# A change to a kernel

A Trainium2 kernel in Tile. Each change is traced through the code before it is run; then its result is given, and at the end why.

## The inputs

From the reference program:

~~~python
D_MODEL = 1024
BATCH = 1
SEQ = 2048
DEPTH = 2
GRID_W = 64
CTX_LEN = 256
N_MIXERS = 4
Q_BLOCK = 128
ROPE_BASE = 10000.0
EPS = 1e-6
F32 = jnp.float32
MLA_HEADS = 16
MLA_Q_RANK = 384
MLA_KV_RANK = 256
MLA_NOPE = 64
MLA_ROPE = 32
MLA_V = 64
MLA_WIDTH = MLA_HEADS * MLA_V
GLA_HEADS = 4
GLA_DK = D_MODEL // 2
GLA_DV = D_MODEL
GLA_GATE_RANK = 16
GLA_GATE_NORM = 16.0
GLA_CHUNK = 64
GQA_HEADS = 16
GQA_KV_HEADS = 4
GQA_HEAD_DIM = 64
GQA_WIDTH = GQA_HEADS * GQA_HEAD_DIM
SSD_INNER = 2 * D_MODEL
SSD_HEAD_DIM = 64
SSD_HEADS = SSD_INNER // SSD_HEAD_DIM
SSD_GROUPS = 4
SSD_STATE = 128
SSD_CONV = 5
SSD_CHUNK = 64
SSD_XBC = SSD_INNER + 2 * SSD_GROUPS * SSD_STATE
kernel_name = "hybrid_prefix_dit_mla_gla_gqa_ssd"
~~~

The reference program's inputs, by name, type and shape:

~~~text
x: float32 [1, 2048, 1024]
c: float32 [1, 1024]
ctx: float32 [1, 256, 1024]
c_ctx: float32 [1024]
ada_w: float32 [2, 1024, 3072]
ada_b: float32 [2, 3072]
norm_g: float32 [2, 1024]
final_g: float32 [1024]
mla_w_in: float32 [1, 1024, 1696]
mla_q_norm: float32 [1, 384]
mla_w_uq: float32 [1, 384, 1536]
mla_kv_norm: float32 [1, 256]
mla_w_ukv: float32 [1, 256, 2048]
mla_w_out: float32 [1, 1024, 1024]
gla_w_in: float32 [1, 1024, 3104]
gla_w_gf: float32 [1, 16, 512]
gla_b_gf: float32 [1, 512]
gla_w_gb: float32 [1, 16, 512]
gla_b_gb: float32 [1, 512]
gla_o_norm: float32 [1, 256]
gla_w_out: float32 [1, 1024, 1024]
gqa_w_in: float32 [0, 1024, 2560]
gqa_q_norm: float32 [0, 64]
gqa_k_norm: float32 [0, 64]
gqa_w_out: float32 [0, 1024, 1024]
ssd_w_in: float32 [0, 1024, 5184]
ssd_conv_w: float32 [0, 5, 3072]
ssd_conv_b: float32 [0, 3072]
ssd_dt_bias_f: float32 [0, 32]
ssd_dt_bias_b: float32 [0, 32]
ssd_a_log_f: float32 [0, 32]
ssd_a_log_b: float32 [0, 32]
ssd_d: float32 [0, 32]
ssd_norm: float32 [0, 2048]
ssd_w_out: float32 [0, 2048, 1024]
~~~

## The kernel

This version passes the check below. Parts that the changes do not touch are left out, as marked.

~~~python
import math
from contextlib import ExitStack
import numpy as np
import concourse.bass as bass
import concourse.tile as tile
from concourse import mybir
from concourse._compat import with_exitstack
F32 = mybir.dt.float32
F32R = mybir.dt.float32r
BF16 = mybir.dt.bfloat16
AF = mybir.ActivationFunctionType
ALU = mybir.AluOpType
AX = mybir.AxisListType
PSUM = bass.MemoryType.PSUM
DRAM = bass.MemoryType.DRAM
P = 128
D = 1024
# ... lines 18 to 20 left out
KT = D // P
# ... lines 22 to 29 left out
class K:
# ... lines 31 to 33 left out
    def hi(self, eng, out, in_):
        nc = self.nc
        if eng == "a":
            return nc.scalar.copy(out, in_)
        if eng == "p":
            return nc.gpsimd.tensor_scalar(out, in_, 1.0, 1.0, op0=ALU.mult, op1=ALU.mult)
        return nc.vector.tensor_copy(out, in_)
    def lo(self, eng, out, in_, h):
        e = self.nc.gpsimd if eng == "p" else self.nc.vector
        return e.tensor_tensor(out, in_, h.bitcast(F32), op=ALU.subtract)
    def mm3(self, ps, terms):
        nc = self.nc
        n = len(terms)
        for i, (ah, al, bh, bl) in enumerate(terms):
# ... lines 48 to 50 left out
def modulation_block(k, layer, nb, w, wp, ps, pt, gT, shT, ng, I, sel, condT, gates, gbc_d, bufs, tag="mod_s", bias=None):
# ... lines 52 to 58 left out
        bias = wp.tile([2, 512], F32, name="mod_b", tag="mod_b", bufs=bufs)
# ... lines 60 to 63 left out
    bank = pt if callable(pt) else lambda pt=pt: pt
    if callable(pt):
        yield
    if nb < 4:
        pt = bank()
        for kk in range(4):
            nc.tensor.matmul(pt[:, 2 * kk:2 * kk + 2], m[:, kk * P:kk * P + P], sel[:, 0:2 * P:P], start=True, stop=True)
        k0 = (nb % 2) * 4
        dst = (shT if nb < 2 else gT)[:, k0:k0 + 4, :]
        src = pt[:, :8].rearrange("p (k c) -> p k c", c=2)
        if nb < 2:
            nc.vector.tensor_copy(dst, src)
        else:
            nc.vector.tensor_scalar(dst, src, 1.0, None, op0=ALU.add)
            nc.vector.tensor_tensor(dst, dst, ng[:, k0:k0 + 4].unsqueeze(2).to_broadcast([P, 4, 2]), op=ALU.mult)
    else:
        for j in range(gates):
            pt = bank()
            nc.tensor.matmul(pt, sel[:, j * P:j * P + P], m, start=True, stop=True)
            gs = wp.tile([P, 512], F32, name="mod_g", tag="mod_g", bufs=1)
            nc.scalar.copy(gs, pt)
# ... lines 85 to 88 left out
        w = wp.tile([P, 4, 512], F32, name="mod_w", tag="mod_w") if dst is None else dst[:, 4 * hf:4 * hf + 4]
# ... lines 90 to 92 left out
def rstd_col(k, pool, ss, n, mhalf):
    nc = k.nc
    v = pool.tile([P, 1], F32, name="rs_v", tag="rs_v")
    nc.vector.tensor_scalar(v, ss, 1.0 / n, EPS, op0=ALU.mult, op1=ALU.add)
# ... lines 97 to 99 left out
def body(ctx, tc, I, out, stop=99, dbg=None):
    nc = tc.nc
    k = K(tc)
    k.I = I
    def pool(name, bufs=2, side="left", space=None):
# ... lines 105 to 164 left out
    def w_in(dst, c0, n, ws, kt):
        nc.sync.dma_start(ws[:, :n], I["mla_w_in"][kt * P:kt * P + P, c0:c0 + n])
        def parts():
            k.hi("a" if c0 == 0 else "p", dst[0][:, kt, :], ws[:, :n])
            k.lo("p" if c0 == 0 and kt % 2 else "v", dst[1][:, kt, :], ws[:, :n], dst[0][:, kt, :])
        return parts
    with pool("p1", 2) as sp, pool("ps1", 2, space=PSUM) as psp:
# ... lines 172 to 176 left out
        pt = psp.tile([P, 512], F32, name="ptr", tag="ptr")
        nc.tensor.transpose(pt[:, :16], crow, ident[:16, :16])
        nc.scalar.activation(condT[:, :, 0:2], pt[:, :16].rearrange("p (c k) -> p k c", c=2), AF.Silu)
        nc.tensor.transpose(pt[:, 16:32], nrow, ident[:16, :16])
        for i in range(2):
            nc.vector.tensor_copy(ng[i], pt[:, 16 + 8 * i:24 + 8 * i])
# ... lines 183 to 187 left out
        for i, s in enumerate("hl"):
# ... lines 189 to 210 left out
        def kv_weights():
            wu = [wap.tile([P, 4 * D + 2 * CTX], F32R, name=f"wu{s}", tag=f"wa{s}") for s in "hl"]
            w2 = [t[:, 0:4 * D].rearrange("p (f c) -> p f c", f=2) for t in wu]
            for hf in (1, 0):
                for f in range(2):
# ... lines 216 to 218 left out
                    k.hi("p", w2[0][:, f, cs], ws)
                    k.lo("v", w2[1][:, f, cs], ws, w2[0][:, f, cs])
# ... lines 221 to 223 left out
            k.hi("p", c2[0], ws[:, 0:2 * CTX])
            k.lo("v", c2[1], ws[:, 0:2 * CTX], c2[0])
            return w2, [c.rearrange("p (f t) -> p f t", f=2) for c in c2]
        groups = [(QR + KVR, 64, "kr")] + [(P * i, P, i) for i in range(5)] + [(QR + KVR + 64 + P * i, P, ("g", i)) for i in range(8)]
        for ci, (c0, n) in enumerate(CHUNKS):
# ... lines 229 to 238 left out
            raw = sp.tile([P, 5, 512], F32, name="raw", bufs=1)
            sq = sp.tile([P, 2, 512], F32, name="sq", bufs=1)
            for (w0, m, what) in groups:
# ... lines 242 to 251 left out
                if what == "kr":
                    t1 = sp.tile([32, 512], F32, name="kt1", tag="s2")
                    t2 = sp.tile([32, 512], F32, name="kt2", tag="s2")
                    nc.vector.tensor_tensor(t1[:, :n], ps[0:32, :n], tab[0:32, :n], op=ALU.mult)
                    nc.vector.tensor_tensor(t2[:, :n], ps[32:64, :n], tab[32:64, :n], op=ALU.mult)
# ... lines 257 to 259 left out
                    k.hi("p", kh[:, :n], t1[:, :n])
                    k.lo("v", kl[:, :n], t1[:, :n], kh[:, :n])
                    store(kr_d[0][:, c0:c0 + n], kh[:, :n].bitcast(F32), 2)
                    store(kr_d[1][:, c0:c0 + n], kl[:, :n].bitcast(F32), 2)
                elif isinstance(what, int):
                    nc.vector.tensor_copy(raw[:, what, :n], ps[:, :n])
# ... lines 266 to 272 left out
                    if what == 4:
                        for j, fs in ((0, range(3)), (1, range(3, 5))):
# ... lines 275 to 279 left out
                            for f in fs:
                                nc.vector.scalar_tensor_tensor(raw[:, f, :n], raw[:, f, :n], gn[:, f:f + 1], rb[:, :n], op0=ALU.mult, op1=ALU.mult)
                        store(cqn_d[ci], raw[:, :, :n], 2)
# ... lines 283 to 303 left out
    def q_weights(f, sp):
        for u in range(2):
# ... lines 306 to 308 left out
            k.hi("p", wqh[:, f, cs], ws)
            k.lo("v", wql[:, f, cs], ws, wqh[:, f, cs])
    with pool("p2c", 2, "right") as cp, pool("p2", 2) as sp, pool("ps2", 6, space=PSUM) as psp:
# ... lines 312 to 316 left out
        def latent(ci):
# ... lines 318 to 321 left out
            for f in range(2):
                k.hi("p", ch[:, f, :n], cq[:, f, :n])
                k.lo("v", cl[:, f, :n], cq[:, f, :n], ch[:, f, :n])
# ... lines 325 to 328 left out
        lat = {0: c_first}
        for ci, (c0, n) in enumerate(CHUNKS):
            ch, cl = lat.pop(ci)
            if 1 <= ci <= 3:
                q_weights(ci - 1, sp)
            if ci == 3:
                cq3[0] = load_c3(0)
            for t in range(n // P):
                ts = slice(t * P, t * P + P)
                vs = sp.tile([P, D], F32, name="vs", bufs=3)
                for g in range(2):
                    ps = psp.tile([P, 512], F32, name="pj")
                    gs = slice(D + g * 512, D + g * 512 + 512)
                    k.mm3(ps, [(ch[:, f, ts], cl[:, f, ts], wuh[:, f, gs], wul[:, f, gs]) for f in range(2)])
                    k.hi("a" if g else "v", vs[:, g * 512:g * 512 + 512], ps)
                tick()
                store(v_d[c0 + t * P:c0 + t * P + P, :], vs)
            for pr in range(NPAIR):
                if pr == 2 and ci + 1 < len(CHUNKS):
                    latent(ci + 1)
                ps = psp.tile([P, 512], F32, name="pj")
                ws = slice(pr * P, pr * P + P)
                k.mm3(ps[:, :n], [(wuh[:, f, ws], wul[:, f, ws], ch[:, f, :n], cl[:, f, :n]) for f in range(2)])
                kk = sp.tile([P, 512], F32, name="kk", bufs=6)
                k.hi("a" if pr % 2 else "v", kk[:, :n], ps[:, :n])
                tick()
                store(k_d[ci][pr], kk[:, :n])
        tick(9)
    w1a.close()
    att = ExitStack()
    kvp = att.enter_context(pool("kv", 1, "right"))
    att_q = ExitStack()
    qsp = att_q.enter_context(pool("qs", 4, "right"))
    pmp = att_q.enter_context(pool("pmx", 3, "right", PSUM))
    kbs = [kvp.tile([P, 8 * D], F32R, name="kbs0"), kvp.tile([P, 4 * T], F32R, name="kbs1")]
    kb = [[kbs[b][:, s * T:s * T + T] for s in range(2)] for b in range(2)]
    kr = [kbs[1][:, s * T:s * T + T] for s in (2, 3)]
    def key_rows():
        for j in range(2):
            for i, r0, s in ((0, 0, 0), (0, 32, 1), (1, 0, 0)):
                tc.keep_in_program_order(nc.sync.dma_start(kr[i][64 * j + r0:64 * j + r0 + 32, :].bitcast(F32), kr_d[s]))
            tc.keep_in_program_order(nc.sync.dma_start(kr[1][64 * j + 32:64 * j + 33, :].bitcast(F32), onesr[:, 0:T // P].bitcast(F32)))
    steps = [(pr, ci) for pr in range(NPAIR) for ci in range(len(CHUNKS))]
    vts, qss, live = {}, {}, {}
    def load_k(pr, ci):
        c0, n = CHUNKS[ci]
        kf = qsp.tile([P, 2, 512], F32, name="kf", tag="qf", bufs=2)
        nc.sync.dma_start(kf[:, 0, :n], k_d[ci][pr])
        def put():
            dst = [kb[pr % 2][s][:, c0:c0 + n] for s in range(2)]
            i_ = k.hi("p", dst[0], kf[:, 0, :n])
            if pr == 0 and ci < 2:
                tc.keep_in_program_order(i_)
            k.lo("p", dst[1], kf[:, 0, :n], dst[0])
        return put
    def load_q(si):
        pr, ci = steps[si]
        c0, n = CHUNKS[ci]
        qf = qsp.tile([P, 2, 512], F32, name="qf", tag="qf", bufs=2)
        nc.sync.dma_start(qf[:, 0, :n], qn_d[ci][pr])
        for j in range(2):
            for u in range(2):
                nc.sync.dma_start(qf[64 * j + 32 * u:64 * j + 32 * u + 32, 1, :n], qr_d[ci][pr, j])
        def put():
            qs = qsp.tile([P, 2, 2, n], F32R, name="qs", tag=f"qs{n}", bufs=3 if n == 512 else 1)
            k.hi("p", qs[:, 0, :, :n], qf[:, :, :n])
            k.lo("p", qs[:, 1, :, :n], qf[:, :, :n], qs[:, 0, :, :n])
            qss[si] = qs
        return put
    tasks, puts = [], []
    def fetch(limit=2):
        if puts and (len(puts) == limit or not tasks):
            puts.pop(0)()
        if tasks:
            f, a = tasks.pop(0)
            puts.append(f(*a))
    closes, closed = [], set()
    def maxima():
        for si, (pr, ci) in enumerate(steps):
            n = CHUNKS[ci][1]
            nq = n // P
            keys = CTX if ci == 0 else T
            qs = qss[si]
            mx = qsp.tile([P, 8, 5], F32, name="mx", bufs=2)
            kh = kb[pr % 2][0]
            npart = -(-keys // 512)
            for t in range(nq):
                for b in range(npart):
                    w = min(512, keys - b * 512)
                    bs = slice(b * 512, b * 512 + w)
                    ps = [pmp.tile([P, 512], F32, name="pmx") for _ in range(2)]
                    for i, kk in enumerate((kh, kr[0])):
                        for j in range(2):
                            js = slice(64 * j, 64 * j + 64)
                            pe_op(nc.tensor.matmul(ps[j][:, :w], qs[js, 0, i, t * P:t * P + P], kk[js, bs], start=(i == 0), stop=(i == 1)))
                    for j in range(2):
                        pe_op(nc.vector.reduce_max(mx[:, j * nq + t, b:b + 1], ps[j][:, :w], axis=AX.X))
                    if (t, b) == (nq - 1, npart - 1):
                        closes.append(close(si, qs, mx, nq, npart))
                    yield
# ... lines 429 to 435 stand in the diff
        yield
        closed.add(si)
# ... lines 438 to 444 stand in the diff
    stream = maxima()
    fed, lead, due = 0, 30, 0.0
    with pool("p2q", 2) as sp, pool("ps2q", 5, space=PSUM) as psp:
        wuh, wul = wqh, wql
        for n_, shp, dt, bufs in (("kk", [P, 512], F32, 4), ("t1", [P, 512], F32, 4), ("t2", [P, 512], F32, 2), ("tabq", [P, 2, 512], F32, 1),
                                  ("ch3", [P, 3, 512], F32R, 2), ("cl3", [P, 3, 512], F32R, 2)):
            sp.tile(shp, dt, name=n_, bufs=bufs)
        def latent(ci):
            n = CHUNKS[ci][1]
            cq = cq3.pop(ci) if ci in cq3 else load_c3(ci)
            ch = sp.tile([P, 3, 512], F32R, name="ch3")
            cl = sp.tile([P, 3, 512], F32R, name="cl3")
            for f in range(3):
                i_ = k.hi("p", ch[:, f, :n], cq[:, f, :n])
                if ci == 0:
                    tc.keep_in_program_order(i_)
                k.lo("v", cl[:, f, :n], cq[:, f, :n], ch[:, f, :n])
            lat[ci] = (ch, cl)
        lat = {}
# ... lines 464 to 470 stand in the diff
                while closes:
                    for _ in closes.pop():
                        pass
        for ci, (c0, n) in enumerate(CHUNKS):
            ch, cl = lat.pop(ci)
            if ci == 1:
                key_rows()
# ... lines 478 to 483 stand in the diff
                if (ci == 1 and pr % 2 == 0) or (ci == 2 and pr < 5) or (ci == 3 and pr in (2, 4)):
                    fetch()
                ps = psp.tile([P, 512], F32, name="pj")
                ws = slice(pr * P, pr * P + P)
                k.mm3(ps[:, :n], [(wuh[:, f, ws], wul[:, f, ws], ch[:, f, :n], cl[:, f, :n]) for f in range(3)])
                kk = sp.tile([P, 512], F32, name="kk", bufs=4)
# ... lines 490 to 496 stand in the diff
            for g in range(2):
                pab = []
                for r in range(2):
                    ps = psp.tile([P, 512], F32, name="pj")
                    ws = slice(D + (2 * g + r) * P, D + (2 * g + r) * P + P)
                    k.mm3(ps[:, :n], [(wuh[:, f, ws], wul[:, f, ws], ch[:, f, :n], cl[:, f, :n]) for f in range(3)])
                    pab.append(ps)
                for r in range(2):
                    t1 = sp.tile([P, 512], F32, name="t1", bufs=4)
                    t2 = sp.tile([P, 512], F32, name="t2")
                    nc.vector.tensor_tensor(t1[:, :n], pab[r][:, :n], tab[:, 0, :n], op=ALU.mult)
                    nc.vector.tensor_tensor(t2[:, :n], pab[1 - r][:, :n], tab[:, 1, :n], op=ALU.mult)
# ... lines 509 to 515 stand in the diff
    wq_.close()
    if stop <= 2:
        dbg(locals())
# ... lines 519 to 525 stand in the diff
            nc.sync.dma_start(vt, v_d[:, pr * P:pr * P + P].rearrange("(t p) c -> p t c", p=P))
            vts[pr] = vt
        RING = 9
        ring = sp.tile([P, RING, 2, 512], F32, name="pe", bufs=1)
        def scores(si, kt, nk):
            pr, ci = steps[si]
            n = CHUNKS[ci][1]
            kh, kl = kb[pr % 2]
            qs = qss[si]
            if kt == 0:
                assert si in closed
                gt = sp.tile([P, 512], F32, name="gt")
                nc.sync.dma_start(gt[:, :n], gate_d[pr, :, CHUNKS[ci][0]:CHUNKS[ci][0] + n])
                live[si] = dict(gt=gt, acc=sp.tile([P, 2, 512], F32, name="acc"), wait=[], open=False)
            st = psp.tile([P, 2, 512], F32, name="st", bufs=2)
            ks = slice(kt * P, kt * P + P)
            terms = [(kh, 0, 0, 64), (kh, 1, 0, 64), (kl, 0, 0, 64), (kr[0], 0, 1, 64), (kr[1], 1, 1, 33)]
            for i, (a, s, r, m) in enumerate(terms):
                for j in range(2):
                    js = slice(64 * j, 64 * j + m)
                    pe_op(nc.tensor.matmul(st[:, j, :n], a[js, ks], qs[js, s, r, :n], start=(i == 0), stop=(i == len(terms) - 1)))
            pe = ring[:, slot(si, kt)]
            nc.scalar.activation(pe[:, :, :n], st[:, :, :n], AF.Exp, scale=SCALE)
            if nk == 2 or kt % 6 > 2:
                add(si, pe)
        def slot(si, kt):
            pr, ci = steps[si]
            return (75 * pr + (3 + 18 * (ci - 1) if ci else 0) + kt) % RING
        def add(si, part):
            n = CHUNKS[steps[si][1]][1]
            st_ = live[si]
            acc = st_["acc"]
            if steps[si][1] == 0:
                st_["wait"].append(part)
                if len(st_["wait"]) == 2:
                    a, b = st_["wait"]
                    nc.gpsimd.tensor_tensor(acc[:, :, :n], a[:, :, :n], b[:, :, :n], op=ALU.add)
            elif not st_["open"]:
                st_["wait"].append(part)
            else:
                nc.gpsimd.tensor_tensor(acc, acc, part, op=ALU.add)
        def thirds(si, kt):
            st_ = live[si]
            part = sp.tile([P, 2, 512], F32, name="part", bufs=1) if kt else st_["acc"]
            s0 = slot(si, kt)
            for j in range(2):
                for c in (0, 256):
                    src = ring[:, s0:s0 + 3, j, c:c + 256].rearrange("p s c -> p c s")
                    pe_op(nc.vector.tensor_reduce(part[:, j, c:c + 256], src, axis=AX.X, op=ALU.add))
            if kt:
                add(si, part)
            else:
                st_["open"] = True
                for pe in st_["wait"]:
                    add(si, pe)
        def values(si, kt, nk):
            pr, ci = steps[si]
            n = CHUNKS[ci][1]
            st_ = live[si]
            if kt == 0:
                st_["po"] = psp.tile([P, 512], F32, name="po", bufs=1)
            po, pe, vt = st_["po"], ring[:, slot(si, kt)], vts[pr]
            for j in range(2):
                pe_op(nc.tensor.matmul(po[64 * j:64 * j + 64, :n], vt[:, kt, 64 * j:64 * j + 64], pe[:, j, :n], start=(kt == 0), stop=(kt == nk - 1)))
        def gated(si):
            n = CHUNKS[steps[si][1]][1]
            st_ = live[si]
            st_["ob"] = sp.tile([P, 512], F32, name="ob")
            nc.vector.tensor_tensor(st_["ob"][:, :n], st_["po"][:, :n], st_["gt"][:, :n], op=ALU.mult)
        def finish(si):
            pr, ci = steps[si]
            n = CHUNKS[ci][1]
            st_ = live.pop(si)
            acc, ob = st_["acc"], st_["ob"]
            pss = pmp.tile([P, 512], F32, name="pmx")
            for j in range(2):
                pe_op(nc.tensor.matmul(pss[64 * j:64 * j + 64, :n], ones[:, 0:64], acc[:, j, :n], start=True, stop=True))
            rs = sp.tile([P, 512], F32, name="rs", bufs=1)
            nc.scalar.activation(rs[:, :n], pss[:, :n], AF.Ln)
            nc.scalar.activation(rs[:, :n], rs[:, :n], AF.Exp, scale=-1.0)
            nc.gpsimd.tensor_tensor(ob[:, :n], ob[:, :n], rs[:, :n], op=ALU.mult)
            (nc.scalar if si == len(steps) - 1 else nc.sync).dma_start(o_d[ci][pr, :, :], ob[:, :n])
        def mods():
            for layer, nb in [(0, 4), (0, 5)] + [(1, nb) for nb in range(6)]:
                w = modulation_load(k, layer, nb, sp)
                yield
                bank = lambda: pmp.tile([P, 512], F32, name="pmx")
                for i, _ in enumerate(modulation_block(k, layer, nb, w, sp, bank(), bank, gT[layer], shT[layer], ng[layer], I, sel, condT, 2 - layer, gbc_d[layer], 1)):
                    if i:
                        yield
                yield
        def first_o():
# ... lines 618 to 625 stand in the diff
            for kt in range(KT):
                for u in range(2):
                    us = slice(u * 512, u * 512 + 512)
                    for i, (a, b) in enumerate(((oh, 0), (oh, 1), (ol, 0))):
                        nc.tensor.matmul(ps[u], a[:, kt, :], wo[kt][b][:, us], start=(kt == i == 0), stop=(kt == KT - 1 and i == 2))
            y0 = ring[:, 0]
            for u in range(2):
                nc.scalar.copy(y0[:, u, :], ps[u])
            nc.scalar.dma_start(y0_d, y0)
        def out_load(b):
            raw = []
            for u in range(2):
                ws = sp.tile([P, 2, D], F32, name="wso", tag="mod_w")
                r0 = 512 * b + 256 * u
                nc.sync.dma_start(ws, I["mla_w_out"][r0:r0 + 256, :].rearrange("(k p) n -> p k n", p=P))
                raw += [ws[:, 0, :], ws[:, 1, :]]
            return raw
        def out_weights(b, raw):
# ... lines 644 to 651 stand in the diff
        rate = (sum(20 if ci else 2 for _, ci in steps) - fed) / (len(items) - 24)
# ... lines 653 to 662 stand in the diff
                next(stream, None)
            cl = list(closes)
            closes.clear()
            for c in cl:
                next(c)
            for si, kt, nk in group:
                if nk > 2 and kt % 6 == 0:
                    thirds(si, kt)
            for si, kt, nk in group:
                values(si, kt, nk)
            while done:
                finish(done.pop(0))
            si, kt, nk = group[-1]
            if kt == nk - 1:
                gated(si)
                done.append(si)
            for c in cl:
                next(c)
            for c in cl:
                next(c, None)
            if nb > 4 and nb % 3 == 0 and i < len(items) - 70:
                next(extra, None)
        for i, (si, kt, nk) in enumerate(items):
            if steps[si][1] == 1 and kt == 6 and steps[si][0] + 1 < NPAIR:
                tasks += [(load_k, (steps[si][0] + 1, c)) for c in range(len(CHUNKS))]
                load_v(steps[si][0] + 1)
            if kt == 0 and steps[si][1]:
                large = [s for s in range(si, len(steps)) if steps[s][1]][1:3]
                for s in range(large[0] + 1, large[1] + 1) if len(large) == 2 else ():
                    tasks.insert(sum(f is load_q for f, _ in tasks), (load_q, (s,)))
            if i % 3 == 1:
                fetch(1)
            if fed < fed0 + rate * (i + 1):
                fed += 1
                next(stream, None)
            scores(si, kt, nk)
            if i == len(items) - 70:
                raw = out_load(0)
            if i == len(items) - 60:
                out_weights(0, raw)
            if i == len(items) - 40:
# ... lines 704 to 711 stand in the diff
            finish(si)
        first_y(*o0)
    att_q.close()
    conds.close()
    if stop <= 3:
        dbg(locals())
        att.close()
        return
    gla = ExitStack()
    wg = gla.enter_context(pool("wg", 1))
    gps = ExitStack()
    pjp = gps.enter_context(pool("psgp", 3, "right", PSUM))
    w4 = [wg.tile([P, 4096], F32R, name=f"w4{i}") for i in range(4)]
    win = [[w4[2 * g + s][:, 0:3072].rearrange("p (k c) -> p k c", c=384) for s in range(2)] for g in range(2)]
    gw = w4[0][0:96, 3072:4096].rearrange("p (d c) -> p d c", d=2)
    wr = [w4[1 + s][:, 3072:3840].rearrange("p (k c) -> p k c", c=96) for s in range(2)]
    def prep(h, sp, g, wbufs=2):
        cs = slice(96 + h * 768 + 384 * g, 480 + h * 768 + 384 * g)
        for kt in range(KT):
            ws = sp.tile([P, 512], F32, name="wsg", tag="wsg", bufs=wbufs)
            wv = ws[:, 0:384]
            nc.sync.dma_start(wv, I["gla_w_in"][kt * P:kt * P + P, cs])
            i_ = k.hi("a" if h == 0 else "p", win[g][0][:, kt, :], wv)
            j_ = k.lo("v", win[g][1][:, kt, :], wv, win[g][0][:, kt, :])
            if h == 0:
                tc.keep_in_program_order(i_)
                tc.keep_in_program_order(j_)
    masks = wg.tile([P, 7, 64], mybir.dt.uint8, name="masks")
    reset = wg.tile([P, 512], BF16, name="reset")
    gbias = wg.tile([P, 2, 4], F32, name="gbias")
    def prep_all(sp):
        for g in (1, 0):
            prep(0, sp, g, 4)
            yield
        ws = sp.tile([P, 512], F32, name="wsg", tag="wsg", bufs=4)
        nc.sync.dma_start(ws[:, :7 * 64], I["masks"].rearrange("p l t -> p (l t)"))
        nc.vector.tensor_copy(masks.rearrange("p l t -> p (l t)"), ws[:, :7 * 64])
        nc.vector.memset(reset, 1.0)
        nc.vector.memset(reset.rearrange("p (c t) -> p c t", t=P)[:, :, 0:1], 0.0)
        nc.sync.dma_start(gbias, I["gla_b_g"])
        for q in range(2):
            ws = sp.tile([P, 512], F32, name="wsg", tag="wsg", bufs=4)
            wv = ws[:, 0:384].rearrange("p (k c) -> p k c", c=96)
            nc.sync.dma_start(wv, I["gla_w_in"][512 * q:512 * q + 512, 0:96].rearrange("(k p) c -> p k c", p=P))
            k.hi("p", wr[0][:, 4 * q:4 * q + 4, :], wv)
            k.lo("v", wr[1][:, 4 * q:4 * q + 4, :], wv, wr[0][:, 4 * q:4 * q + 4, :])
        yield
        for d in range(2):
            ws = sp.tile([P, 512], F32, name="wsg", tag="wsg", bufs=4)
            wt = sp.tile([P, 512], F32R, name="wsh", tag="wsg", bufs=4)
            nc.sync.dma_start(ws[0:96, :], I["gla_w_g"][:, d, :])
            k.hi("v", wt[32:64, :], ws[32:64, :])
            k.hi("v", gw[:, d, :], ws[0:96, :])
            k.lo("v", gw[32:64, d, :], ws[32:64, :], wt[32:64, :])
            yield
    with pool("p4", 2) as sp, pool("ps4", 2, space=PSUM) as psp:
        pre = prep_all(sp)
        hf = sp.tile([P, KT, P], F32, name="hf4", bufs=1)
        gb0 = sp.tile([P, D], F32, name="gb0", bufs=1)
        for n_ in ("ss", "rs_v", "rs_r"):
            sp.tile([P, 1], F32, name=n_, tag=n_)
        sp.tile([P, D], BF16, name="junk", tag="junk", bufs=1)
        sp.tile([P, 512], F32, name="wsg", tag="wsg", bufs=4)
        def finish_rows(t, ps, xt):
            yt = sp.tile([P, D], F32, name="yt", tag="yt")
            for u in range(2):
                us = slice(u * 512, u * 512 + 512)
                nc.vector.tensor_tensor(yt[:, us], ps[u], gb0[:, us], op=ALU.mult)
            nc.gpsimd.tensor_tensor(xt, xt, yt, op=ALU.add)
            norm_rows(k, sp, xt, mhalf, yt)
            if t >= 2 or stop == 4:
                nc.scalar.dma_start(xn_d[t * P:t * P + P, :], xt)
            return yt
        def to_hT(t, xh):
            cond = 1 if t < 2 else 0
            for u in range(2):
                pt = psp.tile([P, 512], F32, name="ptr4", tag="ptr4")
                ks = slice(4 * u, 4 * u + 4)
                for i in range(4):
                    nc.tensor.transpose(pt[:, i * P:i * P + P], xh[:, (4 * u + i) * P:(4 * u + i) * P + P], ident)
                nc.vector.tensor_tensor(hf[:, ks, :], pt.rearrange("p (k t) -> p k t", t=P), gT[1][:, ks, cond:cond + 1].to_broadcast([P, 4, P]), op=ALU.mult)
                nc.gpsimd.tensor_tensor(hf[:, ks, :], hf[:, ks, :], shT[1][:, ks, cond:cond + 1].to_broadcast([P, 4, P]), op=ALU.add)
            h2 = sp.tile([P, 2, KT, P], F32R, name="h24", tag="h24", bufs=1)
            k.hi("a", h2[:, 0], hf)
            k.lo("v", h2[:, 1], hf, h2[:, 0])
            for s in range(2):
                nc.scalar.dma_start(h_d[s][t // 2][:, :, (t % 2) * P:(t % 2) * P + P], h2[:, s].bitcast(F32))
        def load_o(t):
            of = sp.tile([P, KT, P], F32, name="of", tag="of")
            oc, ot = (0, t * P) if t < 2 else (1 + (t - 2) // 4, (t - 2) % 4 * P)
            nc.sync.dma_start(of, o_d[oc][:, :, ot:ot + P].rearrange("k p t -> p k t"))
            return of
        held = []
        ofs = {t: load_o(t) for t in range(1, 3)}
        parts = {}
        def split_o(t):
            of = ofs.pop(t)
            oh, ol = parts[t] = [sp.tile([P, KT, P], F32R, name=f"o{s}", tag=f"o{s}{t % 2}", bufs=1) for s in "hl"]
            k.hi("p" if t == 1 else "a", oh, of)
            k.lo("p" if t == 1 else "v", ol, of, oh)
# ... lines 812 to 814 left out
        for t in range(NT):
# ... lines 816 to 825 left out
            if t:
                oh, ol = parts.pop(t)
            if 0 < t < NT - 1:
                split_o(t + 1)
            for u in range(2 if t else 0):
                us = slice(u * 512, u * 512 + 512)
                p_ = psp.tile([P, 512], F32, name="py", bufs=3)
                k.mm3(p_, [(oh[:, kt, :], ol[:, kt, :], wo[kt][0][:, us], wo[kt][1][:, us]) for kt in range(KT)])
# ... lines 834 to 855 left out
    def terms(ps, ts):
        n = len(ts)
        for i, (ah, al, bh, bl) in enumerate(ts):
# ... lines 859 to 874 left out
    def ranks(ci, hk):
# ... lines 876 to 880 left out
        k.hi("a", rh[:, :256], ps[:96, :256])
        k.hi("v", rT[0:64, cs], rh[0:64, :256].bitcast(F32))
        k.lo("v", rT[64:96, cs], ps[64:96, :256], rh[64:96, :256])
# ... lines 884 to 961 left out
    def block(h, blk, dirs, need_q):
# ... lines 963 to 974 left out
        for d in dirs:
            bd = b[:, d, :w] if d == 0 else b[:, d, :w][:, ::-1]
            nc.vector.tensor_tensor_scan(bd, reset[:, :w], bd, 0.0, op0=ALU.mult, op1=ALU.add)
            nc.scalar.activation(tot[:, d, :w // P], b[:, d, (P - 1 if d == 0 else 0):w:P], AF.Exp, scale=LOG)
        return qk, b, v, tot, w // P
    def khat(d, qk, b, nch):
# ... lines 981 to 986 left out
        nc.vector.tensor_tensor(e[:, :w], e[:, :w], qk[:, 1, :w], op=ALU.mult)
        return e
    def khat_rows(e, nch):
        w = nch * P
        pt = psp.tile([P, 512], F32, name="pk", tag="pk")
        for i in range(nch):
            nc.tensor.transpose(pt[:, i * P:i * P + P], e[:, i * P:i * P + P], ident)
        kt_ = sp.tile([P, 512], F32, name="kt_", tag="kt_", bufs=1)
        nc.scalar.copy(kt_[:, :w], pt[:, :w])
        return kt_
    def updates(kh, v, chunks):
        out_ = {}
        for i, c in enumerate(chunks):
# ... lines 1000 to 1004 left out
    def advance(add, tot_c, s_in, s_out):
        if s_in is None:
            nc.vector.tensor_copy(s_out, add)
        else:
            nc.vector.scalar_tensor_tensor(s_out, s_in, tot_c, add, op0=ALU.mult, op1=ALU.add)
    def core(h, after=None):
# ... lines 1011 to 1017 left out
        for bi, blk in enumerate(order):
# ... lines 1019 to 1033 left out
        def factors(c, li):
# ... lines 1035 to 1038 left out
            if hl == 1:
                nc.vector.tensor_tensor(view(ex, 0, ((1, 2), (2, 256))), view(b, 512, ((-511, 2), (2, 256))), view(b, 513, ((-513, 2), (2, 256))), op=ALU.subtract)
                nc.scalar.activation(ex[:, 0, :], ex[:, 0, :], AF.Exp, scale=LOG)
                nc.vector.tensor_tensor(ex[:, 0, :], ex[:, 0, :], c["qk"][:, 0, :], op=ALU.mult)
# ... lines 1043 to 1046 left out
            for i, (o0, s0, sg) in enumerate(((512, hl - 512, LOG), (0, 512 + hl, -LOG))):
                nc.scalar.activation(view(ex, 512 * i, ((hl, 2), (2 * hl, nn), (1, hl))), view(df, o0, ((s0, 2), (2 * hl, nn), (1, hl))), AF.Exp, scale=sg)
            nc.vector.tensor_tensor(ex, ex, c["qk"], op=ALU.mult)
# ... lines 1050 to 1066 left out
                nc.vector.tensor_copy(half(c["at"], 1, True), four(pg, slice(64, 128)))
# ... lines 1068 to 1077 left out
        def middle(c):
            qe = sp.tile([P, 2, 512], F32, name="qe", tag="qe")
            nc.scalar.activation(qe, c["b"], AF.Exp, scale=LOG)
            nc.vector.tensor_tensor(qe, qe, c["qk"][:, 0, :].unsqueeze(1).to_broadcast([P, 2, 512]), op=ALU.mult)
            c["qe"] = qe
            c["ke"] = khat(0, c["qk"], c["b"], 4)
            c["at"] = sp.tile([P, 512], F32, name="at", tag="at", bufs=1)
# ... lines 1085 to 1087 left out
        def gate(c):
            gt = sp.tile([P, 4, 256], F32, name="gt8", tag="gt8", bufs=1)
            nc.sync.dma_start(gt, gg8_d[c["blk"] * 512:c["blk"] * 512 + 512, h, :].rearrange("(c p) d -> p c d", p=P))
            c["gt"] = gt
        def gate2(c):
            sg = sp.tile([P, 4, 256], F32, name="sg", tag="df", bufs=1)
            nc.scalar.activation(sg, c["gt"], AF.Exp, scale=-1.0)
            nc.scalar.activation(sg, sg, AF.Ln, bias=1.0)
            nc.scalar.activation(sg, sg, AF.Exp, scale=-1.0)
            nc.vector.tensor_tensor(c["gt"], c["gt"], sg, op=ALU.mult)
# ... lines 1098 to 1112 left out
        for blk in range(4):
# ... lines 1114 to 1142 left out
            for i2 in range(2):
                po = psp.tile([P, 2, 256], F32, name="po", tag="po", bufs=1)
                for i1 in range(2):
# ... lines 1146 to 1148 left out
                    nc.tensor.matmul(po[:, i1, :], c["at"][:, cs], c["v"][:, i, :], start=True, stop=False)
                    nc.tensor.matmul(po[:, i1, :], c["qe"][:, 1, cs], s_b[:, n, :], start=False, stop=False)
                    nc.tensor.matmul(po[:, i1, :], c["qe"][:, 0, cs], ss[i], start=False, stop=True)
                nc.vector.tensor_copy(osb[:, 2 * i2:2 * i2 + 2, :], po)
# ... lines 1153 to 1158 left out
            nc.vector.tensor_scalar(sq, sq, 1.0 / 256, EPS, op0=ALU.mult, op1=ALU.add)
            nc.gpsimd.tensor_tensor(rr, sq, mhalf.to_broadcast([P, 4]), op=ALU.pow)
            for i in range(4):
                nc.vector.scalar_tensor_tensor(osb[:, i, :], osb[:, i, :], rr[:, i:i + 1], c["gt"][:, i, :], op0=ALU.mult, op1=ALU.mult)
# ... lines 1163 to 1167 left out
    tc.keep_in_program_order(nc.scalar.preload_act_table_set("natural_log_exp_and_others"))
# ... lines 1169 to 1183 left out
    w2 = {}
    def out_rows(t):
        rs_ = slice(t * P, t * P + P)
        on = fp.tile([P, D], F32, name="on")
# ... lines 1188 to 1190 left out
        oh = fp.tile([P, KT, P], F32R, name="oh6")
        ol = fp.tile([P, KT, P], F32R, name="ol6")
        for u in range(2):
            pt = fps.tile([P, 512], F32, name="ptr6", bufs=1)
            for i in range(4):
                kt = 4 * u + i
                nc.tensor.transpose(pt[:, i * P:i * P + P], on[:, kt * P:kt * P + P], ident)
            pv = pt.rearrange("p (k t) -> p k t", t=P)
            k.hi("a", oh[:, 4 * u:4 * u + 4, :], pv)
            k.lo("v", ol[:, 4 * u:4 * u + 4, :], pv, oh[:, 4 * u:4 * u + 4, :])
            yield
        yield None
        for u in range(2):
            us = slice(u * 512, u * 512 + 512)
            ps = fps.tile([P, 512], F32, name="py6")
            yield from terms(ps, [(oh[:, kt, :], ol[:, kt, :], w2[kt][0][:, us], w2[kt][1][:, us]) for kt in range(KT)])
# ... lines 1207 to 1211 left out
        nc.vector.scalar_tensor_tensor(xt, xt, r, fg, op0=ALU.mult, op1=ALU.mult)
# ... lines 1213 to 1237 left out
    def out_w(b, wp, tag, w):
        t2 = [w4[2 * (1 - b) + s].rearrange("p (k n) -> p k n", k=4) for s in range(2)]
        for kt in range(4):
            for c0 in range(0, D, w):
# ... lines 1242 to 1244 left out
                nc.vector.scalar_tensor_tensor(ws, ws, on_g[:, kt % 2:kt % 2 + 1], gb[:, cs], op0=ALU.mult, op1=ALU.mult)
                k.hi("a", t2[0][:, kt, cs], ws)
                k.lo("v", t2[1][:, kt, cs], ws, t2[0][:, kt, cs])
                yield
            w2[4 * b + kt] = (t2[0][:, kt, :], t2[1][:, kt, :])
# ... lines 1250 to 1293 left out
def norm_rows(k, sp, xt, mhalf, dst=None):
# ... lines 1295 to 1299 left out
    nc.gpsimd.tensor_scalar(xt if dst is None else dst, xt, r, 1.0, op0=ALU.mult, op1=ALU.mult)
def transposed(k, sp, psp, xs, n, gT, shT, cond, ident):
    nc = k.nc
    for kt in range(KT):
        pt = psp.tile([P, 512], F32, name="ptr", tag="ptr")
        for t in range(n // P):
            nc.tensor.transpose(pt[:, t * P:t * P + P], xs[t][:, kt * P:kt * P + P], ident)
        hf = sp.tile([P, 512], F32, name="hf", tag="hf")
        nc.vector.tensor_scalar(hf[:, :n], pt[:, :n], gT[:, kt, cond:cond + 1], shT[:, kt, cond:cond + 1], op0=ALU.mult, op1=ALU.add)
        h2 = sp.tile([P, 2, 512], F32R, name="h2", tag="h2", bufs=10)
        k.hi("a", h2[:, 0, :n], hf[:, :n])
        k.lo("v", h2[:, 1, :n], hf[:, :n], h2[:, 0, :n])
        yield h2
def kernel(**inputs):
# ... lines 1314 to 1316 left out
    arrays = layout({n: np.asarray(v) for n, v in inputs.items()})
    aps = {n: nc.dram_tensor(f"in_{n}", v.shape, mybir.dt.from_np(v.dtype), kind="ExternalInput").ap() for n, v in arrays.items()}
# ... lines 1319 to 1322 left out
    r = run_bass_kernel_spmd(nc, [{f"in_{n}": v for n, v in arrays.items()}], core_ids=[0])
    return r.results[0]["out"]
def layout(inputs):
# ... lines 1326 to 1330 left out
    a["mla_w_in"] = np.concatenate([w[:, :640], kr, kr[:, 16:], kr[:, :16], w[:, 672:]], axis=1)
    wq = inputs["mla_w_uq"][0].reshape(QR, HEADS, 96)
    wr = wq[:, :, 64:][:, :, halves].reshape(QR, 2, 8, 2, 16)
    a["mla_w_uq"] = np.concatenate([wq[:, :, :64].reshape(QR, D), wr.transpose(0, 1, 3, 2, 4).reshape(QR, 512)], axis=1)
    wk = inputs["mla_w_ukv"][0].reshape(KVR, HEADS, P)
    a["mla_w_ukv"] = np.concatenate([wk[:, :, :64].reshape(KVR, D), wk[:, :, 64:].reshape(KVR, D)], axis=1)
# ... lines 1337 to 1340 left out
    a["sel"] = np.repeat(np.eye(32, dtype=f)[:, :2], P, axis=1)
    a["sel"] = np.concatenate([a["sel"]] * 4, axis=0)
    inv = np.float32(10000.0) ** (-np.arange(8, dtype=f) / np.float32(8))
    pos = np.arange(SEQ)
    ang = np.concatenate([(pos // 64).astype(f)[None, :] * inv[:, None], (pos % 64).astype(f)[None, :] * inv[:, None]], axis=0)
    cos = np.concatenate([np.ones((16, CTX)), np.cos(ang.astype(np.float64))], axis=1)
    sin = np.concatenate([np.zeros((16, CTX)), np.sin(ang.astype(np.float64))], axis=1)
    a["tab"] = np.stack([np.tile(cos, (8, 1)), np.tile(sin, (8, 1))], axis=1).astype(f)
    a["tabk"] = np.concatenate([cos, cos, -sin, sin], axis=0).astype(f)
# ... lines 1350 to 1354 left out
    a["gla_w_in"] = np.concatenate(cols, axis=1)
# ... lines 1356 to 1358 left out
    a["gla_w_g"] = np.concatenate([gw, gw, gw], axis=0)
# ... lines 1360 to 1364 left out
    a["masks"] = np.stack([np.concatenate([m[:64, :64], m[64:, 64:]], axis=0) for m in lv], axis=1).astype(f)
    return {n: np.ascontiguousarray(v, dtype=v.dtype) for n, v in a.items()}
~~~

## The check

Each version is built for the chip and then run in the instruction-level simulator with its race detector on. The run must end, and the outputs must be finite and agree with the reference within bounds. A version can fail by a data race, a semaphore race, a deadlock, NaN or inf, wrong values, a read of memory that it has not written, or a refusal by the build. The simulator fills memory that was never written with NaN and refuses most reads of bytes that still belong to an earlier tile. Tile gives a tile its slot at its first write; tiles of one tag take their slots in the order in which the code first writes them, while other ready work may be reordered; a deadlock over slots is found when the kernel is built.

## Change 1, to the kernel above

~~~diff
--- before.py
+++ after.py
@@ -429,7 +429,7 @@
     def close(si, qs, mx, nq, npart):
         n = nq * P
         mc = qsp.tile([P, 8], F32, name="mc", bufs=2)
-        nc.vector.reduce_max(mc[:, :2 * nq], mx[:, :2 * nq, :npart], axis=AX.X)
+        pe_op(nc.vector.reduce_max(mc[:, :2 * nq], mx[:, :2 * nq, :npart], axis=AX.X))
         yield
         pt = pmp.tile([P, 512], F32, name="pmx")
         pe_op(nc.tensor.transpose(pt[:2 * nq, :P], mc[:, :2 * nq], ident))
@@ -438,7 +438,7 @@
         mr = qsp.tile([8, P], F32R, name="mr", bufs=2)
         nc.vector.tensor_scalar(mr[:2 * nq, :], pt[:2 * nq, :P], -1.0, None, op0=ALU.mult)
         for j in range(2):
-            nc.sync.dma_start(qs[64 * j + 32:64 * j + 33, 1, 1, :n].bitcast(F32), mr[j * nq:j * nq + nq, :].bitcast(F32))
+            (nc.scalar if pinned else nc.sync).dma_start(qs[64 * j + 32:64 * j + 33, 1, 1, :n].bitcast(F32), mr[j * nq:j * nq + nq, :].bitcast(F32))
     pinned = False
     def pe_op(i_):
         return tc.keep_in_program_order(i_) if pinned else i_
@@ -464,7 +464,7 @@
         latent(0)
         def feed():
             nonlocal fed, due
-            due += 0.82
+            due += 0.96
             while fed < min(due, lead):
                 fed += 1
                 next(stream, None)
@@ -478,6 +478,8 @@
                 tasks += [(load_k, (0, c)) for c in range(len(CHUNKS))] + [(load_q, (0,)), (load_q, (1,))]
             if ci == 3:
                 tasks.append((load_q, (2,)))
+            if ci == 4:
+                tc.keep_in_program_order(nc.scalar.preload_act_table_set("natural_log_exp_and_others"))
             for pr in range(NPAIR):
                 if pr == 1 and ci + 1 < len(CHUNKS):
                     latent(ci + 1)
@@ -490,7 +492,7 @@
                 k.hi("a", kk[:, :n], ps[:, :n])
                 tick()
                 store(qn_d[ci][pr], kk[:, :n])
-                if ci >= 3 or (ci == 2 and pr >= 4):
+                if ci >= 3:
                     feed()
             tab = sp.tile([P, 2, 512], F32, name="tabq", bufs=1)
             nc.sync.dma_start(tab[:, :, :n], I["tab"][:, :, c0:c0 + n])
@@ -509,7 +511,7 @@
                     nc.gpsimd.tensor_tensor(t1[:, :n], t1[:, :n], t2[:, :n], op=(ALU.subtract if r == 0 else ALU.add))
                     tick()
                     store(qr_d[ci][4 * g:4 * g + 4, :, 16 * r:16 * r + 16, :].rearrange("q h d t -> (q h) d t"), t1[:, :n])
-                    if ci >= 2:
+                    if ci >= 3:
                         feed()
                         feed()
         tick(9)
@@ -519,7 +521,6 @@
         return
     assert len(qss) == 3 and not tasks and not puts
     wo = {}
-    tc.keep_in_program_order(nc.scalar.preload_act_table_set("natural_log_exp_and_others"))
     with pool("p3", 2) as sp, pool("ps3", 2, space=PSUM) as psp:
         def load_v(pr):
             vt = sp.tile([P, NT, P], F32, name="vt")
@@ -618,8 +619,8 @@
             of = sp.tile([P, KT, P], F32, name="of0", tag="vt")
             nc.sync.dma_start(of, o_d[0][:, :, 0:P].rearrange("k p t -> p k t"))
             oh, ol = [qsp.tile([P, KT, P], F32R, name=f"o0{s}", tag="qf", bufs=2) for s in "hl"]
-            k.hi("a", oh, of)
-            k.lo("v", ol, of, oh)
+            tc.keep_in_program_order(k.hi("a", oh, of))
+            tc.keep_in_program_order(k.lo("v", ol, of, oh))
             return oh, ol
         def first_y(oh, ol):
             ps = [pmp.tile([P, 512], F32, name="pmx") for _ in range(2)]
@@ -644,8 +645,8 @@
             w = kvp.tile([P, 8 * D], F32R, name=f"wo{b}", tag=f"kbs{b}")
             w2 = [w[:, 4 * D * s:4 * D * s + 4 * D].rearrange("p (k n) -> p k n", k=4) for s in range(2)]
             for kt in range(4):
-                k.hi("a", w2[0][:, kt, :], raw[kt])
-                k.lo("p" if kt == 2 else "v", w2[1][:, kt, :], raw[kt], w2[0][:, kt, :])
+                tc.keep_in_program_order(k.hi("a", w2[0][:, kt, :], raw[kt]))
+                tc.keep_in_program_order(k.lo("p", w2[1][:, kt, :], raw[kt], w2[0][:, kt, :]))
                 wo[4 * b + kt] = (w2[0][:, kt, :], w2[1][:, kt, :])
         items = [(si, kt, (CTX if ci == 0 else T) // P) for si, (pr, ci) in enumerate(steps) for kt in range((CTX if ci == 0 else T) // P)]
         load_v(0)
@@ -653,10 +654,11 @@
         fed0 = fed
         pinned = True
         done, extra, nv, nb = [], mods(), 0, 0
-        def burst(i, end=False):
+        bursts = {i + (4 if nk == 2 else 1): i + 1 for i, (si, kt, nk) in enumerate(items) if kt % 6 == 5 or kt == nk - 1}
+        def burst(i):
             nonlocal nv, nb, fed
-            group = items[nv:i]
-            nv = i
+            group = items[nv:bursts[i]]
+            nv = bursts[i]
             nb += 1
             if fed < fed0 + rate * i:
                 fed += 1
@@ -704,8 +706,9 @@
                 raw = out_load(1)
             if i == len(items) - 30:
                 o0 = first_o()
-            if i and (items[i - 1][1] % 6 == 5 or items[i - 1][1] == items[i - 1][2] - 1):
+            if i in bursts:
                 burst(i)
+        assert nv == len(items) - 6 and max(bursts) == len(items)
         burst(len(items))
         out_weights(1, raw)
         for si in done:
~~~

### Trace

1. The hunks in order.
- a. `close`: the `reduce_max` into `mc` goes through `pe_op`.
- b. `close`: the DMA of `mr` into `qs` rows 32 and 96 issues from `nc.scalar` when `pinned`.
- c. `feed`: `due` step 0.82 becomes 0.96.
- d. Table preload added in phase `p2q` at `ci == 4`.
- e, f. `feed()` starts at `ci >= 3`.
- g. Old preload before `p3` removed.
- h. `first_o`: split into `oh`, `ol` (tag `qf`) pinned.
- i. `out_weights`: `hi` and `lo` pinned, every `lo` on GpSimd (tags `kbs0`, `kbs1`).
- j. `bursts` dict: time of a burst and extent of its group. Touches `ring`, `po`, `acc`, `part`.
- k. Trigger `if i in bursts`, new assert.

2. Sizes. `20 if ci else 2` maxima yields, `nk` = 2 or 18 and `75 * pr` give 5 chunks (256, then four of 512), T = 2304 and NPAIR = 8. Items per pair: 2 + 4·18 = 74, total 592. The constant 75 is slots, not items: 3 + 72, the context step taking 3 slots.

3. `bursts`. A group end at item e has key e+1 (large) or e+4 (context, kt = 1), value e+1. For a pair at base B, the context items are B, B+1 and ci = 1 is B+2..B+19. Keys: B+5 → B+2, then B+8, B+14, B+20 → themselves. The previous pair's last item B−1 gives key B. No keys collide. Only the context group moves, from i = B+2 to i = B+5. The loop calls `scores(si, kt, nk)` before `burst(i)`, so at the moved burst the scores of ci = 1, kt 0..3 are already traced.

4. The assert. The last item is 591 (kt = 17), key 592 = `len(items)`. The last in-loop burst is key 586, so `nv` = 586 = 592 − 6. It holds, and `burst(592)` finds its key.

5. Does the delay let a ring slot be overwritten before `values` reads it? 75 mod 9 = 3.
- pr = 0: context in slots 0, 1; ci = 1 kt 0..3 in 3, 4, 5, 6. Burst B+8 follows kt 6 in slot 0, already read at B+5.
- pr = 1: context 3, 4; ci = 1 kt 0..3 in 6, 7, 8, 0. Slot 0 held pair 0's kt 12 (57 + 12 = 69, mod 9 = 6; kt 12..17 are 6, 7, 8, 0, 1, 2), all read in burst B. kt 6 takes slot 3 after B+5.
- pr = 7: base 525 mod 9 = 3, the same pattern.
At most 7 of 9 slots are pending at any burst. The context `add` reads its two parts at B+1.

6. Does `acc` with 2 slots deadlock? `acc` is first written in `thirds(si, 0)` for large steps (before that `add` only queues) and at B+1 for context. Burst B: `gated` of step (pr−1, 4), appended to `done`. B+1: context `acc` written, two live. Burst B+5: `finish` (pr−1, 4) frees one. Burst B+8: `thirds` writes ci = 1's `acc` into the freed slot, then `finish` of context. The `add` of kt 3 at B+5 meets `open` False and queues. Two slots suffice.

7. `gt`, `ob`, `po`. `gt` of ci = 1 loads at B+2, while context `gt` lives until `gated` at B+5; the previous `gt` died at burst B. Two live. The next `gt` load at B+20 precedes burst B+20 in the trace, with only ci = 1's `gt` live. `ob`: the previous one is stored in `finish` before context's `gated` in the same burst. `po` (bufs=1): `gated` of the earlier step always precedes the next `values(…, 0, …)`.

8. `assert si in closed` at kt = 0. `close` generators advance only in bursts and in `feed`. Yields to complete per pair: 82. In `p2q`: ci = 3 and ci = 4 each call `feed` 8 + 8 times, 32 calls, `due` = 30.72. `min(due, lead)` = 30, so `fed` = 30. Before: 4 + 8 + 32 = 44 calls × 0.82 = 36.08, also capped at 30. So `fed0` and `rate` = 626/568 ≈ 1.102 are unchanged. Yield 22 ends step 1, at call 23, and `feed` drains `closes`. Step 2 starts at yield 23, in ci = 4, later than before, so `qss[2]` exists: its `fetch` calls are untouched.

9. Does the moved burst starve the stream? `fed` is rate-limited or catches up; the number of bursts per pair stays 13.
- Step 2 needs 42 yields: 12 more, reached near i = 10, closed in burst 14, scored at i = 20.
- Pair 1, B = 74: ci = 1 needs 82 + 22 = 104; 30 + 1.102·i reaches it near i = 67, closed at burst 68 or 74, needed at 76.
- The lead grows: pair 7's ci = 1 needs 596, reached near i = 513, needed at 520, burst 514 or 518 serves (B = 518).
- A step closing between B and B+5 belongs to ci = 2, needed at B+20, or at worst ci = 1. For pair 7 the margin is 5 items before B; pair 1 has 7. The old burst at B+2 came after `scores` of ci = 1 kt 0, so it could not have served ci = 1 either.

10. Several closes in one burst share `pmx` (3 banks), `mc`, `mx` (2 slots each). `mx` of a step that finishes between burst B and the next burst waits for its `close` up to 5 items instead of 2. At about 1.1 to 2 yields per item a 20-yield step cannot finish and a third `mx` start, except across a context step of 2 yields: ci = 4 ends, context, ci = 1 begins. That boundary, yield 82(p+1), falls near i = 47 for p = 0 and at 74p + 47 + 0.4p later, mid-pair, away from B..B+5. The gap there was already 6 items and is unchanged.

11. Hunk a. The pinned `reduce_max` into `mc` sits in VectorE order after the `mx` reduces that feed it and before `thirds`; the PE transpose that reads it is traced later. The previous `mc` reader is an earlier transpose. No backward edge.

12. Hunk b. The Trainium skill, "DMA: Bandwidth & Descriptors", states that a DMA from ACT is HWDGE like one from SP, and that queue placement orders nothing; Tile's dependency on `qs` orders this write before `scores`. Both sides are bitcast to F32, so no cast. Its producer `mr` depends on PE and VectorE work traced earlier.

13. Hunks d, g. At ci = 4 ScalarE runs only copies, which "ScalarE: Activation LUTs" lists in every set. `Exp` and `Ln` share the preloaded set. The activations inside `modulation_block` are partly left out.

14. Hunks h, i. `oh`, `ol` take `qf` slots at item 562; loads on that tag have ended or been put by then through `fetch(1)`. `out_weights(0)` at item 532 takes tag `kbs0`, whose last readers are pair 6's scores and maxima, ending by item 517. `out_weights(1)` follows the last burst; `kbs1` readers are all earlier. The GpSimd `lo` reads SBUF only and writes F32R, the form used at kt == 2; it follows ScalarE's `hi`, traced just before. `raw` slots (`mod_w`, 2) free after these reads, and `out_load(1)` at 552 comes later.

15. Weighing. No overwrite, slot cycle or failed assert follows from the printed lines. The riskiest new access is the delayed `values` read of the context slots; `3 + 18 * (ci - 1)` in `slot` with `RING = 9` keeps them intact until B+8. A scheduling deadlock from the extra pinning remains possible but is not shown. The version is expected to pass.

Verdict before the run: it passes the check (chance of passing: 80 in 100).

### Result

The version deadlocked.

~~~text
DeadlockException: Deadlock detected!
Tile vt_7255 (needed by I-7256, InstDMACopy from kernel.py::527) is waiting for a slot of tag 'vt' (without tag= or offset=, a tile's tag is its name) of pool 'p3' (bufs=2); all of that tag's slots are held by vt_5067, vt_5252.
Tile mod_w_7307 (needed by I-7308, InstDMACopy from kernel.py::90) is waiting for a slot of tag 'mod_w' (without tag= or offset=, a tile's tag is its name) of pool 'p3' (bufs=2); all of that tag's slots are held by mod_w_5949, mod_w_5951.
Tile mod_b_7807 (needed by I-7808, InstDMACopy from kernel.py::60) is waiting for a slot of tag 'mod_b' (without tag= or offset=, a tile's tag is its name) of pool 'p3' (bufs=1); all of that tag's slots are held by mod_b_6449.
Tile qs_6686 (needed by I-6687, InstTensorScalarPtr from kernel.py::39) is waiting for a slot of tag 'qs512' of pool 'qs' (bufs=3); all of that tag's slots are held by qs_5229, qs_5716, qs_6290.
Tile kf_7257 (needed by I-7258, InstDMACopy from kernel.py::376) is waiting for a slot of tag 'qf' of pool 'qs' (bufs=2); all of that tag's slots are held by qf_6620, qf_7100.
Tile gt_7036 (needed by I-7037, InstDMACopy from kernel.py::539) is waiting for a slot of tag 'gt' (without tag= or offset=, a tile's tag is its name) of pool 'p3' (bufs=2); all of that tag's slots are held by gt_6064, gt_6565.
Tile mx_6377 (needed by I-6384, InstTensorReduce from kernel.py::425) is waiting for a slot of tag 'mx' (without tag= or offset=, a tile's tag is its name) of pool 'qs' (bufs=2); all of that tag's slots are held by mx_5852, mx_6334.
Tile pmx_6399 (needed by I-6401, InstMatmult from kernel.py::423) is waiting for a slot of tag 'pmx' (without tag= or offset=, a tile's tag is its name) of pool 'pmx' (bufs=3); all of that tag's slots are held by pmx_6378, pmx_6379, pmx_6398.
If the tiles on a line above must be live at the same time, raise bufs= for their tag or give some of them another tag.
  line 1323, in kernel: with tile.TileContext(nc) as tc:
~~~

## Trying a fix

`mx_6377` waits for a slot held by `mx_5852` and `mx_6334`. The numbers lie 43 apart, which fits a context step's two yields: ci = 4, context, then ci = 1. Near item 47 the stream reaches yields 82 to 85 before burst 50 advances `closes`. I-6384, a pinned `reduce_max` into `mx_6377`, is thus traced before the `close` reduction that would free `mx_5852`. Hunk a pins that reduction too, so VectorE must keep it behind I-6384: a cycle. The `pmx` line follows, since `pmx_6378` and `pmx_6379` await these reduces. A repair must free `mx` before a third is written. Tracing the pinned reduction at the step's end does so without SBUF for a third `mx`; the burst then drops its first `next(c)`.

~~~diff
--- before.py
+++ after.py
@@ -425,5 +425,7 @@
                         pe_op(nc.vector.reduce_max(mx[:, j * nq + t, b:b + 1], ps[j][:, :w], axis=AX.X))
                     if (t, b) == (nq - 1, npart - 1):
-                        closes.append(close(si, qs, mx, nq, npart))
+                        c = close(si, qs, mx, nq, npart)
+                        next(c)
+                        closes.append(c)
                     yield
     def close(si, qs, mx, nq, npart):
@@ -666,6 +668,4 @@
             cl = list(closes)
             closes.clear()
-            for c in cl:
-                next(c)
             for si, kt, nk in group:
                 if nk > 2 and kt % 6 == 0:
~~~

Each `mx` is now read by its final reduction before the next step's first reduce, so the pinned VectorE order agrees with the slots. `mc` lives longer, until the burst's transpose, but at most ci = 4 and context wait together, and it has two slots. The remaining two generator stages match the burst's two loops, and `feed` still drains them. No memory is added. A second deadlock from the pins in `out_weights` or `first_o`, or a race, could have been hidden. Chance of passing: 82 in 100.

The patched version passed the check.

The run confirms that the slot cycle is gone and that no second fault stood behind it in this check; the patched version was not run on a chip. The patch cures the fault and keeps every hunk, hunk a's pin included. It gives up the reduction's place inside the burst, and `mc` is held longer. "A repair must free `mx` before a third is written" is too strong: a third slot for `mx` would also break the cycle by the count, though that was not run. The 43 in the try is the distance from `mx_6334` to the waiting `mx_6377`; the two holders, `mx_5852` and `mx_6334`, lie 482 apart.

## Why change 1 failed

The rule comes from the code and the message: tiles that are live together in a pinned order need as many slots. Before the change the same three `mx` tiles overlapped, but the reduction into `mc` was unpinned and could run ahead of the pinned `reduce_max` that waited for the slot. No kernel is built.

On a chip. The build stops while the instructions are being ordered, so no program exists and nothing reaches a chip.

The trace in hindsight. Step 10 found the place and dismissed it: "The gap there was already 6 items and is unchanged." It assumed that an unchanged gap is harmless and tested only the moved burst at B+5. Its own figure, yield 82 near i = 47, lies between bursts 44 and 50. Counting three yields further puts the third `mx` write at item 50, ahead of `burst(50)`, against `bufs=2`.

Step 11 then closed the pinned reduction with "No backward edge", which is false. It checked the data producers and the `mc` slot, but not that this reduction releases an `mx` slot. Step 15 is therefore false where it says that no slot cycle follows from the printed lines.

One slip in step 5: "Slot 0 held pair 0's kt 12". By its own list kt 12 is in slot 6 and slot 0 held kt 15; the conclusion there stands. Step 8 puts yield 22 at call 23; `due` is 21.12 at call 22 and `while fed < min(due, lead)` then takes `fed` to 22, so it is call 22. In step 9 "The lead grows" is false: its own margins before B shrink from 7 items at pair 1 to 5 at pair 7, and no burst has key 514 (the keys there are 512 and 518). Burst 518 still serves, so no assert fails.

To carry over. When a change pins an instruction that is the last reader of a pooled tile, count the tiles of that tag that are first written before it in trace order and are still unreleased there, and compare with `bufs`. If they are more, and an instruction that is pinned ahead of it needs one of the tiles that must wait, an overlap that the unpinned version could survive by reordering becomes a cycle. A short step between two long ones is a likely place.
